# A change to a kernel

A Trainium2 kernel in raw Bass. Each change is traced through the code before it is run; then its result is given, and at the end why.

## The inputs

From the reference program:

~~~python
D_MODEL = 1024
BATCH = 1
SEQ = 256
DEPTH = 2
HEAD_DIM = 64
A_HEADS = 8
A_KV = 2
B_HEADS = 8
B_KV = 2
C_HEADS = 16
D_FF = 2816
GRID_W = 64
Q_BLOCK = 128
WINDOW = 128
NA_KH = 8
NA_KW = 16
ROPE_THETA = 10000.0
EPS = 1e-6
EVEN_IN = (A_HEADS + 2 * A_KV + B_HEADS + 2 * B_KV) * HEAD_DIM
EVEN_OUT = (A_HEADS + B_HEADS) * HEAD_DIM
ODD_IN = 3 * C_HEADS * HEAD_DIM
ODD_OUT = C_HEADS * HEAD_DIM
NEG_INF = -1e30
DEPTH_2 = 1
N_ATTN_HEADS = 8
ATTN_HEAD_DIM = 64
ATTN_WIDTH = N_ATTN_HEADS * ATTN_HEAD_DIM
N_REC_HEADS = 4
REC_HEAD_DIM = 128
REC_WIDTH = N_REC_HEADS * REC_HEAD_DIM
D_MIX = ATTN_WIDTH + REC_WIDTH
IN_COLS = 3 * ATTN_WIDTH + N_ATTN_HEADS + 4 * REC_WIDTH
CONV_WIDTH = 3
FOX_BLOCK = 128
HGRN_CHUNK = 64
LN_EPS = 1e-5
RMS_EPS = 1e-6
DEEPNORM_ALPHA = (2.0 * DEPTH_2) ** 0.25
DEEPNORM_BETA = (8.0 * DEPTH_2) ** -0.25
_drawn_inputs = setup_inputs
def setup_inputs(seed=0):
    out = dict(first_inputs(seed))
    for name, value in second_inputs(seed + 1).items():
        if name != "x":
            out[name + "_2"] = value
    return out
def setup_inputs(seed=0):
    import zlib
    import numpy as np
    out = dict(_drawn_inputs(seed))
    spreads = {}
    factors = {'a_q_norm': 6.509,
     'a_k_norm': 7.196,
     'b_sink': 8.0,
     'c_rel_bias': 3.087,
     'fox_f_bias_2': 4.666,
     'fox_norm_g_2': 3.433,
     'hgrn_norm_g_2': 6.089,
     'ln_mix_b_2': 2.846,
     'conv_b_2': 8.0,
     'ln_ffn_b_2': 2.737}
    for name, (base, spread) in spreads.items():
        noise = np.random.default_rng([zlib.crc32(name.encode()), seed]).standard_normal(out[name].shape)
        drawn = base * np.exp(spread * noise) if base else spread * noise
        out[name] = __import__('jax').numpy.asarray(drawn.astype(out[name].dtype))
    for name, factor in factors.items():
        out[name] = (out[name] * factor).astype(out[name].dtype)
    return out
~~~

## The kernel

This version passes the check below. Parts that the changes do not touch are left out, as marked.

~~~python
from contextlib import ExitStack
import numpy as np
import concourse.bass as bass
from concourse import mybir
F32 = mybir.dt.float32
F32R = mybir.dt.float32r
I32 = mybir.dt.int32
U32 = mybir.dt.uint32
ACT = mybir.ActivationFunctionType
ALU = mybir.AluOpType
AX_X = mybir.AxisListType.X
P = 128
S = 256
TB = S // P
DM = 1024
# ... lines 16 to 18 left out
RING = 3
# ... lines 20 to 25 left out
HD = 64
SCALE = HD ** -0.5
GRID_W = 64
NA_KW = 16
REL_W = 2 * NA_KW - 1
REL_H = 15
# ... lines 32 to 36 left out
C_WIN = C_ROPE + 4 * TB * HD
# ... lines 38 to 54 left out
    rope = [np.concatenate([cr, cr, cc, cc], 1), np.concatenate([-sr, sr, -sc, sc], 1),
            np.concatenate([c1, c1], 1), np.concatenate([-s1, s1], 1)]
    for n, r in enumerate(rope):
        for tb in range(TB):
# ... lines 59 to 61 left out
    for tb in range(TB):
# ... lines 63 to 66 left out
    first = np.clip(c - NA_KW // 2, 0, GRID_W - NA_KW)
# ... lines 68 to 78 left out
def build(nc, io, out):
    ctx = ExitStack()
    with ctx:
# ... lines 82 to 87 left out
        def sem(name):
            return ctx.enter_context(nc.semaphore(name))
# ... lines 90 to 109 left out
        ss = sb("ss", [P, 24])
        nt = sb("nt", [P, 4, 24])
        mx = sb("mx", [P, 16, 2])
        negm = sb("negm", [P, 16, 2])
# ... lines 114 to 116 left out
        sink = sb("sink", [P, 8])
        neg_sink = sb("neg_sink", [P, 8])
# ... lines 119 to 125 left out
        PS = ctx.enter_context(nc.psum_tensor("ps", [P, 8, 512], F32))
# ... lines 127 to 130 left out
        win_mask = consts[:, C_WIN:C_WIN + TB * S]
# ... lines 132 to 137 left out
        PJ = arena[:, 0:3072].rearrange("p (t n) -> p t n", t=TB)
        R = arena[:, 3072:5632].rearrange("p (t n) -> p t n", t=TB)
        rope_t1 = arena[:, 5632:6912].rearrange("p (b n) -> p b n", b=2)
        rope_t2 = arena[:, 6912:8192].rearrange("p (b n) -> p b n", b=2)
# ... lines 142 to 144 left out
        bias = arena[:, :].rearrange("p (h t k) -> p h t k", h=16, t=TB)
# ... lines 146 to 160 left out
        QK_hi = as_f32r("qk_hi", "qk_feat", [P, 16, S])
# ... lines 162 to 172 left out
        even_v_hi, even_v_lo = (V_hi[:, a, :].rearrange("p (m h w d) -> p m h w d", h=2, w=2, d=HD) for a in range(2))
        even_v_src = PJ.rearrange("p t (b n) -> p (t b) n", b=2)[:, :, 640:768].rearrange("p m (h d) -> p m h d", d=HD)
# ... lines 175 to 199 left out
        first_unit, total = {}, 0
# ... lines 201 to 239 left out
        def load_unit(sp, n, src, view, i=0):
            slot = n % RING
            if n >= RING:
                sp.wait_ge(w_lo_ready, 3 * i + (n - RING + 1))
            sp.dma_start(view(raw[slot]), src).then_inc(w_landed[slot], 16)
# ... lines 245 to 252 left out
        def tok_src(w, half, col):
            return w[half * 512:(half + 1) * 512, col:col + 512].rearrange("(k p) n -> p k n", p=P)
# ... lines 255 to 261 left out
        def feat_unit(pe, n, bank, i=0, ready=None, between=None, parts=(0, 1)):
# ... lines 263 to 300 left out
        def tok_unit(pe, n, half, banks, ready=None, done=None, between=None, parts=(0, 1)):
# ... lines 302 to 319 left out
        def down_unit(pe, n, first, last_unit, i=0, between=None):
# ... lines 321 to 342 left out
        dlink = chain("dve_step")
        alink = chain("act_step")
        plink = chain("pool_step")
        def rsqrt(dve, x, n, out=None, done=None):
# ... lines 347 to 366 left out
            def __init__(self, at, second_unit, gain, banks, wides, lo_after, early_split=False):
                self.at, self.second_unit, self.banks, self.early_split = at, second_unit, banks, early_split
                self.gain, self.wides, self.lo_after = gain, wides, lo_after
# ... lines 370 to 387 left out
            def ready(self, pe, k):
                pe.wait_ge(self.lo, 16 * self.at + (5 + k if k < 4 else 9 + k))
# ... lines 390 to 403 left out
            def act(self, act):
                self.act_square(act, 0)
                for q in range(4):
                    self.act_hi(act, q)
                for q in range(1, 4):
                    self.act_square(act, q)
# ... lines 410 to 426 left out
            def dve(self, dve):
                if not self.early_split:
                    split_lo(dve, self.second_unit)
                self.dve_rs(dve)
# ... lines 431 to 449 left out
            def __init__(self, at, second_unit, src, banks=(0, 1, 2, 3)):
                self.at, self.banks, self.second_unit, self.src = at, banks, second_unit, src
            def quarters(self, half):
                return [(q, tb, h) for q, (tb, h) in enumerate(QUARTERS) if half is None or h == half]
            def pe(self, pe, half=None):
                for q, tb, half in self.quarters(half):
                    pe.wait_ge(self.normed, self.at * 4 + q + 1)
                    if self.banks[q] in self.banks[:q]:
                        pe.wait_ge(self.lo, self.at * 4 + q - 1)
                    for k in range(4):
                        kk = 4 * half + k
                        m = pe.transpose(PS[:, self.banks[q], k * P:(k + 1) * P], self.src[:, tb, kk * P:(kk + 1) * P], ident)
                    m.then_inc(self.turned, 1)
            def ready(self, pe, k):
                if k in (0, 4):
                    pe.wait_ge(self.lo, self.at * 4 + (2 if k == 0 else 4))
            def act(self, act, half=None):
                for q, tb, half in self.quarters(half):
                    act.wait_ge(self.turned, self.at * 4 + q + 1)
                    act.activation(h_hi[:, 4 * half:4 * half + 4, tb * P:(tb + 1) * P],
                                   PS[:, self.banks[q], :].rearrange("p (k t) -> p k t", k=4), ACT.Copy)\
                       .then_inc(self.hi, 1)
            def dve(self, dve, half=None):
                for q, tb, half in self.quarters(half):
                    dve.wait_ge(self.hi, self.at * 4 + q + 1)
                    o = h_lo[:, 4 * half:4 * half + 4, tb * P:(tb + 1) * P]
                    h = h_hi[:, 4 * half:4 * half + 4, tb * P:(tb + 1) * P].bitcast(F32)
                    dve.tensor_tensor(o, PS[:, self.banks[q], :].rearrange("p (k t) -> p k t", k=4), h, ALU.subtract)\
                       .then_inc(self.lo, 1)
                if self.second_unit is not None:
                    split_lo(dve, self.second_unit)
        class Ffn:
# ... lines 482 to 487 left out
            def __init__(self, at, name, wg, wu, wd, norm, after, conv=False):
                self.u0, self.b = first_unit[name], at * FF_STEPS
                self.wg, self.wu, self.wd, self.norm, self.conv = wg, wu, wd, norm, conv
                self.after, self.banks_before = after, 3 * at
                if conv:
                    self.tap2 = sem(name + "_tap2")
                    self.tap1 = sem(name + "_tap1")
                    self.a_conv = sem(name + "_a_conv")
                    self.u_conv = sem(name + "_u_conv")
# ... lines 497 to 540 left out
            def conv_tap2(self, act, which, i, at):
                act.wait_ge(w_released, self.u0 + 1 + which + at)
                dst = ffn_act if which == 0 else ffn_up
                for t in range(2):
                    tile = i * 2 + (22 * which + t)
                    m = act.activation(dst[:, t * S:(t + 1) * S], PS[:, which, t * S:(t + 1) * S], ACT.Identity,
                                       bias=convc[:, 3, bass.ds(tile, 1)], scale=convc[:, 2, bass.ds(tile, 1)])
# ... lines 548 to 564 left out
            def act_step(self, act, i, first):
# ... lines 566 to 591 left out
                hi = gu_last_hi if last else gu_hi[:, :, :]
                act.activation(hi, ffn_gu.rearrange("p (t s) -> p t s", t=2), ACT.Copy)\
                   .then_inc(self.guhi_done, 1)
            def act(self, act):
                self.act_step(act, 0, True)
                self.act_step(act, 1, False)
                with act.Fori(1, FF_STEPS - 2) as i:
                    self.act_step(act, i + 1, False)
                self.act_step(act, FF_STEPS - 1, False)
                split_hi(act, self.u0 + 3 * FF_STEPS + 1)
            def dve_step(self, dve, i, first):
# ... lines 603 to 633 left out
                hi, lo = (gu_last_hi, gu_last_lo) if last else (gu_hi[:, :, :], gu_lo[:, :, :])
                dve.tensor_tensor(lo, ffn_gu.rearrange("p (t s) -> p t s", t=2), hi.bitcast(F32), ALU.subtract)\
                   .then_inc(self.gulo_done, 1)
            def dve(self, dve, then=None, following=None):
# ... lines 638 to 641 left out
                for q, (tb, half) in enumerate(QUARTERS):
                    if q == 3:
                        dve.wait_ge(w_released, self.u0 + 3 * FF_STEPS)
# ... lines 645 to 652 left out
                    m.then_inc(self.after, 1)
                    if then is not None:
                        then(q, tb, half)
# ... lines 656 to 667 stand in the diff
                    following.pe_turn(pe, 0)
                    following.pe_turn(pe, 1)
                tok_unit(pe, self.u0 + j, half, self.banks[c], ready=self.ready if c == 0 else None,
                         done=out_bank_done if half else None, between=None if following is None else turns)
                if following is not None:
                    following.pe_turn(pe, 2)
            def act(self, act, j):
                split_hi(act, self.u0 + j + LOOKAHEAD)
            def dve(self, dve, j, then=None, following=None):
# ... lines 677 to 681 left out
                for tb in range(TB):
                    if tb == 0:
                        dve.wait_ge(out_bank_done, self.done_before + c + 1)
                    else:
                        dve.wait_ge(w_released, self.u0 + j + 1)
# ... lines 687 to 697 left out
        class Proj:
            class Feat:
                def __init__(self, col, bank, free, out, lo=None, scaled=None):
                    self.col, self.bank, self.free, self.out, self.lo = col, bank, free, out, lo
                    self.scaled = scaled
            class Tok:
                def __init__(self, col, bank, free, out, lo=None):
                    self.col, self.bank, self.free, self.out, self.lo = col, bank, free, out, lo
            def __init__(self, name, w, norm, chunks):
# ... lines 707 to 718 left out
            def sp(self, sp):
# ... lines 720 to 724 left out
            def wait_read(self, eng, chunks):
                eng.wait_ge(self.act_out, chunks)
                eng.wait_ge(self.dve_out, chunks)
                if self.late and self.feats(chunks):
                    eng.wait_ge(self.lo_out, self.feats(chunks))
# ... lines 730 to 736 left out
            def pe(self, pe, n, parts=(0, 1)):
                _, chunk, j = self.units[n]
# ... lines 739 to 741 left out
                ready = self.norm.ready if n < 2 and j == n else None
                def turn(pe):
# ... lines 744 to 758 left out
            def act(self, act, n, split=True):
# ... lines 760 to 766 left out
                src = self.sums(chunk)
# ... lines 768 to 781 left out
            def dve(self, dve, n, split=True):
# ... lines 783 to 788 left out
                src = self.sums(chunk)
                if self.late and isinstance(chunk, Proj.Feat):
                    self.norm.wait_wide(dve)
                    self.norm.scale(dve, chunk.scaled, src).then_inc(self.dve_out, 1)
# ... lines 793 to 804 left out
                if chunk.lo is not None:
                    dve.tensor_tensor(chunk.lo, src, chunk.out.bitcast(F32), ALU.subtract).then_inc(self.dve_out, 1)
                else:
                    dve.tensor_copy(chunk.out[:, 1, :], src[:, 1, :]).then_inc(self.dve_out, 1)
            def pool(self, pool, n):
                c, chunk, _ = self.units[n]
                if isinstance(chunk, Proj.Feat):
                    pool.wait_ge(self.act_out, c + 1)
# ... lines 813 to 819 stand in the diff
                self.pairs_at = {s: pair for pair, s in enumerate(out_steps)}
                self.values_after, self.by_pool = {}, by_pool
                self.causal, self.rows_reversed, self.inputs_free = causal, rows_reversed, inputs_free
# ... lines 823 to 827 left out
                self.turned = sem(name + "_turned")
# ... lines 829 to 831 left out
                self.hi = sem(name + "_hi")
# ... lines 833 to 845 left out
            def pe_turn(self, pe, g):
# ... lines 847 to 850 left out
                bank, _, _, _ = self.pt(g)
# ... lines 852 to 856 left out
            def pe_values(self, pe, g):
                pe.wait_ge(self.pt_lo_ready, g + 1)
                _, hi, lo, _ = self.pt(g)
# ... lines 860 to 865 left out
                else:
                    bank = self.out_banks[g // 2]
# ... lines 868 to 875 left out
            def pe(self, pe, s):
                if not self.causal and 3 <= s <= self.n + 2:
                    self.pe_turn(pe, s - 3)
                if s < self.n:
                    self.pe_scores(pe, s)
                if 5 <= s <= self.n + 4:
                    self.pe_values(pe, s - 5)
                if self.causal and 3 <= s <= self.n + 2:
                    self.pe_turn(pe, s - 3)
            def dve_max(self, dve, g):
                dve.wait_ge(self.scores, g + 1)
                b = self.bias(g)
                if b is None:
                    dlink(dve, dve.tensor_reduce(mx[:, g, :], PS[:, g % 2, :].rearrange("p (t k) -> p t k", t=TB),
                                                 AX_X, ALU.max))
                    dve.tensor_scalar(negm[:, g, :], mx[:, g, :], -SCALE, None, ALU.mult).then_inc(self.max_ready, 1)
# ... lines 892 to 894 left out
                for tb, (at, n, ab) in enumerate(self.spans()):
# ... lines 896 to 899 left out
                        o, i = (z.rearrange("p (a k) -> p a k", k=GRID_W) for z in (o, i))
                    to = mx if self.has_sink(g) else negm
# ... lines 902 to 908 stand in the diff
            def act_exp(self, act, g):
                act.wait_ge(self.max_ready, g + 1)
                if g >= 2:
                    act.wait_ge(self.turned, g - 1)
# ... lines 913 to 915 left out
                for tb, (at, n, _) in enumerate(self.spans()):
                    src = PS[:, g % 2, at:at + n] if raw_scores else s_sb[:, g % 2, at:at + n]
# ... lines 918 to 925 left out
            def scale(self, eng, g):
                eng.wait_ge(self.inverse, g + 1)
                for tb in range(TB):
                    p = p_sb[:, g % 2, tb * S:(tb + 1) * S]
# ... lines 930 to 936 stand in the diff
                if g >= 2:
                    act.wait_ge(self.out_ready, g - 1)
                bank, hi, _, n = self.pt(g)
                act.activation(hi[:, 0:n], bank[:, 0:n], ACT.Copy).then_inc(self.pt_hi_ready, 1)
            def dve_turned(self, dve, g):
                dve.wait_ge(self.pt_hi_ready, g + 1)
                bank, hi, lo, n = self.pt(g)
# ... lines 944 to 947 left out
            def halves(self, pair):
                for a in range(2):
                    rows = slice(a * HD, (a + 1) * HD)
                    yield rows, PS[rows, self.out_banks[pair], a * S:(a + 1) * S]
            def act(self, act, s):
# ... lines 953 to 957 left out
                if pair is not None:
                    if self.inputs_free is not None and pair == 0:
                        act.wait_ge(w_released, self.inputs_free)
                    act.wait_ge(self.out_ready, 2 * pair + 2)
                    for rows, src in self.halves(pair):
                        m = act.activation(h_hi[rows, pair, :], src, ACT.Copy)
                    m.then_inc(self.hi, 1)
# ... lines 965 to 971 stand in the diff
                if s < self.n:
                    self.dve_max(dve, s)
                pair = self.pair_of(s - 1)
                if pair is not None:
                    dve.wait_ge(self.hi, pair + 1)
                    for rows, src in self.halves(pair):
                        m = dve.tensor_tensor(h_lo[rows, pair, :], src, h_hi[rows, pair, :].bitcast(F32), ALU.subtract)
                    m.then_inc(self.lo, 1)
            def ready(self, pe, k):
# ... lines 981 to 1027 stand in the diff
                t2 = rope_t2[:, buf, :].rearrange("p (h d) -> p h d", d=HD)
                w = 16 if br == 0 else 32
# ... lines 1030 to 1046 left out
            def tables(self, pool):
                pool.wait_ge(self.const, 32)
                for tb in range(TB):
                    for part in range(2):
                        pool.tensor_tensor(gain_cos[:, tb, part], rope_tab(0, tb), qk_gain[:, part], ALU.mult)
                        for half in range(2):
                            o, z = (y.rearrange("p (g a w) -> p g a w", a=2, w=16)[:, :, half, :]
                                    for y in (gain_sin[:, tb, part], rope_tab(1, tb)))
                            g = qk_gain[:, part].rearrange("p (g a w) -> p g a w", a=2, w=16)[:, :, 1 - half, :]
# ... lines 1056 to 1113 stand in the diff
                dve.wait_ge(ready, q + 1)
                dve.bn_stats(bn[:, tb, half, :], X[:, tb, half * 512:(half + 1) * 512]).then_inc(stats_done, 1)
            return stats
        def layer_norm(dve, at, g, b, rows_in, done):
# ... lines 1118 to 1124 left out
            for tb, half in QUARTERS:
# ... lines 1126 to 1128 left out
                dve.scalar_tensor_tensor(x, x, ss[:, tb:tb + 1], b[:, f], ALU.mult, ALU.add).then_inc(done, 1)
        class FinalNorms:
            def __init__(self):
                self.square = sem("final_square")
            def act(self, act):
                for q, (tb, half) in enumerate(QUARTERS):
                    act.wait_ge(final_x, q + 1)
                    act.activation(T[:, 2 * q:2 * q + 2, :], X[:, tb, half * 512:(half + 1) * 512].rearrange(
                        "p (a s) -> p a s", a=2), ACT.Square, scale=1.0 / 32.0,
                        accum_out=ss[:, 2 * half + tb:2 * half + tb + 1]).then_inc(self.square, 1)
# ... lines 1139 to 1163 left out
        class FoxGates:
            def __init__(self):
                self.wf_in = sem("fox_wf_in")
                self.t_ready = sem("fox_t_ready")
                self.f_done = sem("fox_f_done")
                self.f_chain = sem("fox_f_chain")
                self.c_ready = sem("fox_c_ready")
                self.c_turned = sem("fox_c_turned")
                self.cq_ready = sem("fox_cq_ready")
                self.c_wide = sem("fox_c_wide")
                self.bias_done = sem("fox_bias_done")
# ... lines 1175 to 1217 left out
        class Recurrence:
            def __init__(self, proj):
# ... lines 1220 to 1362 left out
            def dve_level_read(self, dve, n):
# ... lines 1364 to 1369 left out
                src = PS[:, 3, :].rearrange("p (b c w) -> p b c w", b=8, w=m)
# ... lines 1371 to 1384 left out
        class RecOut:
            def __init__(self, att, rec, norm):
                self.att, self.rec, self.norm = att, rec, norm
                self.fox_read = sem("mix_fox_read")
                self.gained = sem("mix_gained")
                self.rec_square = sem("mix_rec_square")
            def pool(self, pool):
                pool.wait_ge(gain_in, 16 * 2)
                pool.wait_ge(self.rec.gate_ready, 1)
                for tb in range(TB):
                    m = pool.tensor_tensor(hg_gate[:, tb, :], hg_gate[:, tb, :], rowvec[:, 1, 512:1024], ALU.mult)
                m.then_inc(self.gained, 1)
# ... lines 1397 to 1419 left out
            def act(self, act):
                sq = arena[:, 5120:6144].rearrange("p (t n) -> p t n", t=TB)
                for tb in range(TB):
                    act.wait_ge(self.rec.o_done, tb + 1)
                    act.activation(sq[:, tb, :], PS[:, tb, :], ACT.Square).then_inc(self.rec_square, 1)
# ... lines 1425 to 1433 left out
            def dve(self, dve):
                dve.wait_ge(self.gained, 1)
                for tb in range(TB):
                    x = XN[:, tb, 512:1024]
                    dlink(dve, dve.tensor_tensor(x.rearrange("p (h d) -> p h d", d=P),
                                                 PS[:, tb, :].rearrange("p (h d) -> p h d", d=P),
                                                 ss[:, 16 + tb * 4:20 + tb * 4].unsqueeze(2).to_broadcast([P, 4, P]),
                                                 ALU.mult))
                    dve.tensor_tensor(x, x, hg_gate[:, tb, :], ALU.mult).then_inc(self.norm.normed, 1)
# ... lines 1443 to 1446 left out
        n_ffn2_0 = LateNorm(2, first_unit["ffn2_0"] + 1, 32, wides=2, **after_out)
# ... lines 1448 to 1461 left out
        def even_q(g, tb):
            return even_slot(g, 5 * (g // 8) + g % 4, slice(tb * P, (tb + 1) * P))
        def even_k(g):
            return even_slot(g, 5 * (g // 8) + 4, slice(0, S))
        def even_v(g, kb):
            br, h = divmod(g, 8)
            return [z[:, 2 * kb + br, h // 4].rearrange("p w d -> p (w d)") for z in (even_v_hi, even_v_lo)]
        def odd_slot(g, slot, tokens):
            rows = slice((g % 2) * HD, (g % 2 + 1) * HD)
            return QK_hi[rows, slot, tokens], odd_lo(slice(slot, slot + 1))[rows, 0, tokens]
# ... lines 1472 to 1486 stand in the diff
                            lambda g, kb: (V_hi[:, kb, g * HD:(g + 1) * HD], fox_v_lo[:, kb, g * HD:(g + 1) * HD]),
# ... lines 1488 to 1495 stand in the diff
            return Feat((first // 8) * DM + j * 256, bank, free, QK_hi[:, at, :], odd_lo(at), odd_scaled(at))
        def odd_v(c, bank, free):
            f = slice(c * 512, (c + 1) * 512)
            return Tok(2 * DM + c * 512, bank, free, V_hi[:, :, f], odd_v_lo[:, :, f])
        odd_in = Proj("odd_in", io["odd_w_qkv"][0], n_mix_1,
                      [odd_qk(0, 0, 6, 0), odd_qk(8, 0, 7, 0), odd_qk(0, 1, 6, 1), odd_qk(8, 1, 7, 2), odd_v(0, 4, 0),
                       odd_qk(0, 2, 6, 3), odd_qk(8, 2, 7, 4), odd_qk(0, 3, 6, 6), odd_qk(8, 3, 7, 7), odd_v(1, 6, (8, 9))])
        att_odd.values_after[4] = lambda pe: odd_in.wait_read(pe, 10)
        def rec_feat(col, j, bank, free, slot, lo=None):
# ... lines 1505 to 1508 left out
        rec_in = Proj("rec_in", io["w_in_2"][0], n_emb,
                      [rec_feat(FR, 0, 6, 0, 12), rec_feat(FR, 1, 7, 0, 12),
# ... lines 1511 to 1513 left out
                       rec_feat(QA, 1, 6, 7, 0, fox_q_lo), rec_feat(KA, 1, 7, 7, 4, fox_k_lo), Tok(IR, 6, 9, V[:, :, 512:1024]),
                       Tok(GR, 6, 10, hg_gate)])
        fox = FoxGates()
# ... lines 1517 to 1523 stand in the diff
        ffn2_1 = Ffn(3, "ffn2_1", io["ffn2_w_gate"][1], io["ffn2_w_up"][1], io["ffn2_w_down"][1], n_ffn2_1, final_x)
        rec_proj = OutProj("rec_out", io["w_o_2"][0], n_gated.ready, mixed_x, 2, ((4, 5), (6, 7)), alpha=ALPHA)
        w_up = io["w_up_2"][0]
# ... lines 1527 to 1538 stand in the diff
        ODD += att(9, 15) + [("out", 0)] + att(15, 19) + [("out", 1)] + att(19, 23) + [("out", 2), ("out", 3)]
        ODD_NEEDS = {0: 2, 4: 4, 5: 5, 8: 7, 12: 9}
        REC = [("unit", 0), ("unit", 1), ("unit", 2), ("fox_gates", 0), ("fox_z", 0), ("fox_chain", 0), ("gates", 0),
# ... lines 1542 to 1572 left out
        def _(sp):
# ... lines 1574 to 1589 left out
            for q, (tb, half) in enumerate(QUARTERS):
                sp.wait_ge(out_x, q + 1)
                f = slice(half * 512, (half + 1) * 512)
                sp.dma_start(out[0, tb * P:(tb + 1) * P, f], X[:, tb, f]).then_inc(out_stored, 16)
            sp.wait_ge(out_stored, 16 * 4)
        @block.gpsimd
        def _(pool):
            def load_rel(part):
                for b in range(2):
                    src = bass.AP(tensor=io["c_rel_bias"].tensor, offset=8 * part * REL_H * REL_W + (5 - b) * REL_W - 48,
# ... lines 1600 to 1606 left out
            pool.dma_start(consts[:, P:], io["consts"][:, P:C_SEL]).then_inc(consts_in, 16)
            pool.dma_start(conv_rows[:, 0:3, :], io["conv_w_2"][0].rearrange("a (k n) -> k a n", n=P)).then_inc(rows_in, 16)
            pool.dma_start(conv_rows[:, 3, :], io["conv_b_2"][0].rearrange("(k n) -> k n", n=P)).then_inc(rows_in, 16)
            pool.dma_start(sink[:, :], io["b_sink"][0].partition_broadcast(P)).then_inc(sink_in, 16)
            pool.dma_start(fbias[:, :], io["fox_f_bias_2"][0].rearrange("(h a) -> h a", a=1)).then_inc(sink_in, 16)
            pool.dma_start(qk_gain[:, 0], io["a_q_norm"][0].partition_broadcast(P)).then_inc(even_turn.const, 16)
# ... lines 1613 to 1620 stand in the diff
                    load_rel(part)
                pool.wait_ge(bias_in, 16 * 2 * (part + 1))
                plink(pool, pool.tensor_scalar(rel_rows[:, :], rel_rows[:, :], 8.0, None, ALU.mult))
# ... lines 1624 to 1639 left out
            pool.dma_start(rowvec[:, 0, :], io["final_norm"].partition_broadcast(P)).then_inc(vec_in, 16)
            pool.dma_start(rowvec[:, 1, :], io["ln_emb_g_2"].partition_broadcast(P)).then_inc(vec_in, 16)
            pool.dma_start(V[:, 0, :], io["ln_emb_b_2"].partition_broadcast(P)).then_inc(vec_in, 16)
# ... lines 1643 to 1651 left out
            pool.dma_start(rowvec[:, 1, 512:1024], io["hgrn_norm_g_2"][0].partition_broadcast(P)).then_inc(gain_in, 16)
            rec_out.pool(pool)
            pool.wait_ge(att_fox.out_ready, 8)
            pool.dma_start(rowvec[:, 0, :], io["ln_mix_g_2"][0].partition_broadcast(P)).then_inc(vec2_in, 16)
            pool.wait_ge(n_gated.normed, 2 * 4)
            pool.dma_start(rowvec[:, 1, :], io["ln_mix_b_2"][0].partition_broadcast(P)).then_inc(vec2_in, 16)
            pool.wait_ge(n_conv.normed, 3 * 4)
            pool.dma_start(rowvec[:, 0, :], io["ln_ffn_g_2"][0].partition_broadcast(P)).then_inc(vec3_in, 16)
            pool.dma_start(rowvec[:, 1, :], io["ln_ffn_b_2"][0].partition_broadcast(P)).then_inc(vec3_in, 16)
            pool.wait_ge(vec3_in, 32)
        @block.scalar
        def _(act):
# ... lines 1664 to 1670 left out
                n_ffn1_0.act_square(act, q)
            ffn1_0.act(act)
# ... lines 1673 to 1683 stand in the diff
                elif what == "att":
                    att_even.act(act, n)
# ... lines 1686 to 1733 left out
        def _(dve):
# ... lines 1735 to 1743 left out
            ffn1_0.dve(dve, following=n_mix_0)
            n_mix_0.dve(dve)
# ... lines 1746 to 1752 stand in the diff
                    dve.tensor_copy(convc[:, :, :], PS[:, 2, 0:176].rearrange("p (a k) -> p a k", a=4))\
# ... lines 1754 to 1761 stand in the diff
                    att_even.dve(dve, n)
                elif what == "out":
                    even_out.dve(dve, n, following=n_ffn2_0)
# ... lines 1765 to 1824 left out
        def _(pe):
# ... lines 1826 to 1829 left out
                n_ffn1_0.pe_turn(pe, q)
            ffn1_0.pe(pe, following=n_mix_0)
# ... lines 1832 to 1837 stand in the diff
                        m = pe.transpose(PS[:, 2, 44 * a:44 * (a + 1)], conv_rows[:, a, :],
                                         consts[0:44, C_IDENT:C_IDENT + 44])
# ... lines 1840 to 1842 left out
                elif what == "att":
                    if n in (0, 8):
                        even_turn.ready(pe, n // 8)
                    if n == 5:
                        pe.wait_ge(even_turn.v_lo, 2)
                    att_even.pe(pe, n)
                    if n == 0:
# ... lines 1850 to 1857 stand in the diff
            ffn1_1.pe(pe, following=n_mix_1)
            for what, n in ODD:
                if what == "unit":
                    odd_in.pe(pe, n)
                elif what == "att":
                    if n in ODD_NEEDS:
                        odd_in.wait_read(pe, ODD_NEEDS[n])
# ... lines 1865 to 1911 left out
def kernel(**inputs):
# ... lines 1913 to 1917 left out
    arrays, io = {}, {}
    for name in _INS + ["consts"]:
# ... lines 1920 to 1926 left out
        io[name] = nc.dram_tensor(f"in_{name}_dram", a.shape, _mybir.dt.from_np(a.dtype), kind="ExternalInput").ap()
# ... lines 1928 to 1931 left out
~~~

## The check

Each version is built for the chip and then run in the instruction-level simulator with its race detector on. The run must end, and the outputs must be finite and agree with the reference within bounds. A version can fail by a data race, a semaphore race, a deadlock, NaN or inf, wrong values, a read of memory that it has not written, or a refusal by the build. The simulator fills memory that was never written with NaN and refuses most reads of bytes that still belong to an earlier tile.

## Change 1, to the kernel above

~~~diff
--- before.py
+++ after.py
@@ -656,12 +656,12 @@
                     if following is not None:
                         following.dve_after(dve, q)
         class OutProj:
-            def __init__(self, name, w, ready, after, at, banks, alpha=None):
+            def __init__(self, name, w, ready, after, at, banks, alpha=None, halves=(0, 1)):
                 self.u0, self.w, self.ready, self.after, self.alpha = first_unit[name], w, ready, after, alpha
-                self.done_before, self.banks = 2 * at, banks
+                self.done_before, self.banks, self.halves = 2 * at, banks, halves
             def sp(self, sp):
                 for j in range(4):
-                    load_unit(sp, self.u0 + j, tok_src(self.w, j // 2, (j % 2) * 512), tok_view)
+                    load_unit(sp, self.u0 + j, tok_src(self.w, self.halves[j // 2], (j % 2) * 512), tok_view)
             def pe(self, pe, j, following=None):
                 half, c = divmod(j, 2)
                 def turns(pe):
@@ -813,7 +813,7 @@
                     pool.tensor_tensor(chunk.lo, chunk.scaled, chunk.out.bitcast(F32), ALU.subtract)\
                         .then_inc(self.lo_out, 1)
         class Attention:
-            def __init__(self, name, heads, q, k, v, bias, pt_banks, out_steps=range(7, 23, 2), out_banks=(4, 5) * 4, by_pool=False, sink_of=None, causal=False,
+            def __init__(self, name, heads, q, k, v, bias, pt_banks, out_steps=range(7, 23, 2), out_banks=(4, 5) * 4, by_pool=lambda g: False, sink_of=None, causal=False,
                          rows_reversed=False, inputs_free=None):
                 self.n, self.q, self.k, self.v, self.bias = heads, q, k, v, bias
                 self.pt_banks, self.out_banks, self.sink_of = pt_banks, out_banks, sink_of
@@ -902,7 +902,7 @@
                     m = dve.tensor_tensor_reduce(o, i, bb, -SCALE, 3e38, ALU.add, ALU.min, to[:, g, tb:tb + 1])
                 if self.has_sink(g):
                     dlink(dve, m)
-                    m = dve.tensor_scalar(negm[:, g, :], mx[:, g, :], neg_sink[:, g - 8:g - 7], None, ALU.min)
+                    m = dve.tensor_scalar(negm[:, g, :], mx[:, g, :], neg_sink[:, g % 8:g % 8 + 1], None, ALU.min)
                 m.then_inc(self.max_ready, 1)
             def has_sink(self, g):
                 return self.sink_of is not None and self.sink_of(g) is not None
@@ -930,7 +930,7 @@
                     m = eng.tensor_scalar(p, p, rinv[:, g, tb:tb + 1], None, ALU.mult)
                 m.then_inc(self.scaled, 1)
             def pool(self, pool, s):
-                if 2 <= s <= self.n + 1:
+                if 2 <= s <= self.n + 1 and self.by_pool(s - 2):
                     self.scale(pool, s - 2)
             def act_turned(self, act, g):
                 act.wait_ge(self.turned, g + 1)
@@ -965,7 +965,7 @@
             def dve(self, dve, s):
                 if 2 <= s <= self.n + 1:
                     self.dve_inverse(dve, s - 2)
-                    if not self.causal and not self.by_pool:
+                    if not self.causal and not self.by_pool(s - 2):
                         self.scale(dve, s - 2)
                 if 4 <= s <= self.n + 3:
                     self.dve_turned(dve, s - 4)
@@ -981,47 +981,49 @@
                 pe.wait_ge(self.lo, k + 1)
         class EvenTurn:
             BANKS = ((0, 1, 3), (6, 7, 6))
+            BRANCH = (1, 0)
             def __init__(self, proj):
                 self.proj = proj
-                self.rope = [sem("even_rope_a"), sem("even_rope_b")]
+                self.rope = [sem("even_rope_window"), sem("even_rope_axial")]
                 self.turned = sem("even_turned")
                 self.const = sem("even_const")
                 self.tables_ready = sem("even_tables")
                 self.squares = sem("even_squares")
-                self.rotated = sem("even_rotated")
+                self.roots = sem("even_roots")
                 self.v_hi = sem("even_v_hi")
                 self.v_lo = sem("even_v_lo")
                 self.act_read = sem("even_act_read")
                 self.dve_read = sem("even_dve_read")
-            def pe(self, pe, br):
-                if br == 1:
+            def pe(self, pe, o):
+                br = self.BRANCH[o]
+                if o == 1:
                     self.proj.wait_read(pe, 3)
-                pe.wait_ge(self.rope[br], TB)
+                pe.wait_ge(self.rope[o], TB)
                 for slot in range(5):
-                    bank = self.BANKS[br][slot // 2]
-                    if br == 1 and slot == 4:
+                    bank = self.BANKS[o][slot // 2]
+                    if o == 1 and slot == 4:
                         pe.wait_ge(self.dve_read, 3 + 1)
                     for tb in range(TB):
                         m = pe.transpose(PS[:, bank, (slot % 2) * S + tb * P:(slot % 2) * S + (tb + 1) * P],
                                          R[:, tb, br * 640 + slot * P:br * 640 + (slot + 1) * P], ident)
                     if slot % 2 or slot == 4:
                         m.then_inc(self.turned, 1)
-            def ready(self, pe, br):
-                pe.wait_ge(self.dve_read, 3 * br + 3)
-            def evac(self, eng, br, j):
+            def ready(self, pe, o):
+                pe.wait_ge(self.dve_read, 3 * o + 3)
+            def evac(self, eng, o, j):
                 w = 2 if j < 2 else 1
-                src = PS[:, self.BANKS[br][j], 0:w * S].rearrange("p (a s) -> p a s", a=w)
-                eng.wait_ge(self.turned, 3 * br + j + 1)
-                at = slice(5 * br + 2 * j, 5 * br + 2 * j + w)
+                src = PS[:, self.BANKS[o][j], 0:w * S].rearrange("p (a s) -> p a s", a=w)
+                eng.wait_ge(self.turned, 3 * o + j + 1)
+                at = slice(5 * self.BRANCH[o] + 2 * j, 5 * self.BRANCH[o] + 2 * j + w)
                 return QK_hi[:, at, :], even_lo(at), src
-            def act(self, act, br):
+            def act(self, act, o):
                 for j in range(3):
-                    hi, _, src = self.evac(act, br, j)
+                    hi, _, src = self.evac(act, o, j)
                     act.activation(hi, src, ACT.Copy).then_inc(self.act_read, 1)
-                if br == 0:
-                    self.proj.wait_read(act, 3)
-                    for twin in range(2):
-                        act.activation(even_v_hi[:, :, :, twin], even_v_src, ACT.Copy).then_inc(self.v_hi, 1)
+            def act_values(self, act):
+                self.proj.wait_read(act, 2)
+                for twin in range(2):
+                    act.activation(even_v_hi[:, :, :, twin], even_v_src, ACT.Copy).then_inc(self.v_hi, 1)
             def products(self, eng, link, br, tb, buf):
                 x = PJ[:, tb, 768 * br:768 * br + 640].rearrange("p (h d) -> p h d", d=HD)
                 t1 = rope_t1[:, buf, :].rearrange("p (h d) -> p h d", d=HD)
@@ -1056,58 +1058,52 @@
                             m = pool.tensor_tensor(o, z, g, ALU.mult)
                 m.then_inc(self.tables_ready, 1)
             def act_squares(self, act):
-                self.proj.wait_read(act, 2)
+                self.proj.wait_read(act, 3)
                 act.activation(R[:, :, 0:640], PJ[:, :, 0:640], ACT.Square).then_inc(self.squares, 1)
-            def dve_rotate(self, dve):
-                self.proj.wait_read(dve, 2)
-                dve.wait_ge(self.tables_ready, 1)
-                t1, t2 = self.products(dve, dlink, 0, 0, 0)
-                dlink(dve, dve.tensor_tensor(t1, t1, t2, ALU.add))
+            def window(self, eng, link, tb):
+                self.proj.wait_read(eng, 2)
+                eng.wait_ge(self.tables_ready, 1)
+                t1, t2 = self.products(eng, link, 1, tb, tb)
+                t1, t2, r = rope_t1[:, tb, :], rope_t2[:, tb, :], R[:, tb, 640:1280]
+                eng.tensor_tensor(r[:, 0:512].rearrange("p (s b d) -> p b s d", b=2, d=HD),
+                                  t1[:, 0:512].rearrange("p (b s d) -> p b s d", b=2, d=HD),
+                                  t2[:, 0:512].rearrange("p (b s d) -> p b s d", b=2, d=HD), ALU.add)
+                eng.tensor_tensor(r[:, 512:640], t1[:, 512:640], t2[:, 512:640], ALU.add).then_inc(self.rope[0], 1)
+            def dve_roots(self, dve):
                 dve.wait_ge(self.squares, 1)
                 for tb in range(TB):
                     m = dve.tensor_reduce(ss[:, tb * 10:(tb + 1) * 10],
                                           R[:, tb, 0:640].rearrange("p (h d) -> p h d", d=HD), AX_X, ALU.add)
                 dlink(dve, m)
                 dlink(dve, dve.tensor_scalar(ss[:, 0:20], ss[:, 0:20], 1.0 / HD, EPS_RMS, ALU.mult, ALU.add))
-                rsqrt(dve, ss[:, 0:20], 20)
-                for tb in range(TB):
-                    if tb:
-                        dve.wait_ge(self.rotated, 1)
-                    t1, r, rs = rope_t1[:, tb, :], R[:, tb, 0:640], ss[:, tb * 10:(tb + 1) * 10]
-                    dve.tensor_tensor(r[:, 0:512].rearrange("p (s b d) -> p s b d", b=2, d=HD),
-                                      t1[:, 0:512].rearrange("p (b s d) -> p s b d", b=2, d=HD),
-                                      rs[:, 0:8].rearrange("p (b s) -> p s b", b=2).unsqueeze(3).to_broadcast([P, 4, 2, HD]),
-                                      ALU.mult)
-                    dve.tensor_tensor(r[:, 512:640].rearrange("p (h d) -> p h d", d=HD),
-                                      t1[:, 512:640].rearrange("p (h d) -> p h d", d=HD),
-                                      rs[:, 8:10].unsqueeze(2).to_broadcast([P, 2, HD]), ALU.mult)\
-                       .then_inc(self.rope[0], 1)
-            def pool(self, pool):
-                self.proj.wait_read(pool, 2)
-                pool.wait_ge(self.tables_ready, 1)
-                t1, t2 = self.products(pool, plink, 0, 1, 1)
-                pool.tensor_tensor(t1, t1, t2, ALU.add).then_inc(self.rotated, 1)
+                rsqrt(dve, ss[:, 0:20], 20, done=self.roots)
+            def pool_axial(self, pool):
                 self.proj.wait_read(pool, 3)
                 pool.wait_ge(self.rope[0], TB)
                 for tb in range(TB):
-                    if tb:
-                        pool.wait_ge(self.rope[1], tb)
-                    self.products(pool, plink, 1, tb, 1)
-                    t1, t2, r = rope_t1[:, 1, :], rope_t2[:, 1, :], R[:, tb, 640:1280]
-                    pool.tensor_tensor(r[:, 0:512].rearrange("p (s b d) -> p b s d", b=2, d=HD),
-                                       t1[:, 0:512].rearrange("p (b s d) -> p b s d", b=2, d=HD),
-                                       t2[:, 0:512].rearrange("p (b s d) -> p b s d", b=2, d=HD), ALU.add)
-                    pool.tensor_tensor(r[:, 512:640], t1[:, 512:640], t2[:, 512:640], ALU.add).then_inc(self.rope[1], 1)
-            def dve(self, dve, br):
+                    t1, t2 = self.products(pool, plink, 0, tb, tb)
+                    plink(pool, pool.tensor_tensor(t1, t1, t2, ALU.add))
+                pool.wait_ge(self.roots, 1)
+                for tb in range(TB):
+                    t1, r, rs = rope_t1[:, tb, :], R[:, tb, 0:640], ss[:, tb * 10:(tb + 1) * 10]
+                    pool.tensor_tensor(r[:, 0:512].rearrange("p (s b d) -> p s b d", b=2, d=HD),
+                                       t1[:, 0:512].rearrange("p (b s d) -> p s b d", b=2, d=HD),
+                                       rs[:, 0:8].rearrange("p (b s) -> p s b", b=2).unsqueeze(3).to_broadcast([P, 4, 2, HD]),
+                                       ALU.mult)
+                    pool.tensor_tensor(r[:, 512:640].rearrange("p (h d) -> p h d", d=HD),
+                                       t1[:, 512:640].rearrange("p (h d) -> p h d", d=HD),
+                                       rs[:, 8:10].unsqueeze(2).to_broadcast([P, 2, HD]), ALU.mult)\
+                        .then_inc(self.rope[1], 1)
+            def dve(self, dve, o):
                 for j in range(3):
-                    hi, lo, src = self.evac(dve, br, j)
-                    dve.wait_ge(self.act_read, 3 * br + j + 1)
+                    hi, lo, src = self.evac(dve, o, j)
+                    dve.wait_ge(self.act_read, 3 * o + j + 1)
                     dve.tensor_tensor(lo, src, hi.bitcast(F32), ALU.subtract).then_inc(self.dve_read, 1)
-                if br == 0:
-                    for twin in range(2):
-                        dve.wait_ge(self.v_hi, twin + 1)
-                        dve.tensor_tensor(even_v_lo[:, :, :, twin], even_v_src, even_v_hi[:, :, :, twin].bitcast(F32),
-                                          ALU.subtract).then_inc(self.v_lo, 1)
+            def dve_values(self, dve):
+                for twin in range(2):
+                    dve.wait_ge(self.v_hi, twin + 1)
+                    dve.tensor_tensor(even_v_lo[:, :, :, twin], even_v_src, even_v_hi[:, :, :, twin].bitcast(F32),
+                                      ALU.subtract).then_inc(self.v_lo, 1)
         stats_done = sem("stats_done")
         def stats_of(dve, ready):
             def stats(q, tb, half):
@@ -1472,15 +1468,18 @@
         def fox_part(g, slot, lo, tokens):
             rows = slice((g % 2) * HD, (g % 2 + 1) * HD)
             return QK_hi[rows, slot + g // 2, tokens], lo[rows, g // 2, tokens]
-        att_even = Attention("att_even", 16, even_q, even_k, even_v, lambda g: None if g < 8 else win_mask,
-                             (2, 3),
-                             sink_of=lambda g: None if g < 8 else sink[:, g - 8:g - 7])
+        def even_head(g):
+            return (g + 8) % 16
+        att_even = Attention("att_even", 16, lambda g, tb: even_q(even_head(g), tb), lambda g: even_k(even_head(g)),
+                             lambda g, kb: even_v(even_head(g), kb), lambda g: win_mask if g < 8 else None,
+                             (2, 3), by_pool=lambda g: g >= 8,
+                             sink_of=lambda g: sink[:, g:g + 1] if g < 8 else None)
         att_odd = Attention("att_odd", 16,
                             lambda g, tb: odd_slot(g, g // 2, slice(tb * P, (tb + 1) * P)),
                             lambda g: odd_slot(g, 8 + g // 2, slice(0, S)),
                             lambda g, kb: [z[:, kb, g // 2 * P:(g // 2 + 1) * P] for z in (V_hi, odd_v_lo)],
                             lambda g: bias_flat[:, g], (2, 3), out_steps=(9, 10, 11, 13, 15, 17, 19, 21),
-                            out_banks=(4, 5, 6, 7, 4, 5, 4, 5), by_pool=True, rows_reversed=True, inputs_free=first_unit["odd_in"] + 12)
+                            out_banks=(4, 5, 6, 7, 4, 5, 4, 5), by_pool=lambda g: True, rows_reversed=True, inputs_free=first_unit["odd_in"] + 12)
         att_fox = Attention("att_fox", 8,
                             lambda g, tb: fox_part(g, 0, fox_q_lo, slice(tb * P, (tb + 1) * P)),
                             lambda g: fox_part(g, 4, fox_k_lo, slice(0, S)),
@@ -1488,8 +1487,8 @@
                             lambda g: fox_bias[g], (2, 2), causal=True)
         Feat, Tok = Proj.Feat, Proj.Tok
         even_in = Proj("even_in", io["even_w_in"][0], n_mix_0,
-                       [Tok(0, 6, 0, PJ[:, :, 0:512]), Tok(512, 4, 0, PJ[:, :, 512:1024]),
-                        Tok(1024, 6, 1, PJ[:, :, 1024:1536])])
+                       [Tok(1024, 6, 0, PJ[:, :, 1024:1536]), Tok(512, 4, 0, PJ[:, :, 512:1024]),
+                        Tok(0, 6, 1, PJ[:, :, 0:512])])
         even_turn = EvenTurn(even_in)
         def odd_qk(first, j, bank, free):
             at = slice(first + 2 * j, first + 2 * j + 2)
@@ -1517,7 +1516,7 @@
         rec = Recurrence(rec_in)
         rec_out = RecOut(att_fox, rec, n_gated)
         ffn1_0 = Ffn(0, "ffn1_0", io["ffn1_w_gate"][0], io["ffn1_w_up"][0], io["ffn1_w_down"][0], n_ffn1_0, n_mix_0.x_ready)
-        even_out = OutProj("even_out", io["even_w_out"][0], att_even.ready, n_ffn2_0.x_ready, 0, ((6, 7), (0, 1)))
+        even_out = OutProj("even_out", io["even_w_out"][0], att_even.ready, n_ffn2_0.x_ready, 0, ((6, 7), (0, 1)), halves=(1, 0))
         ffn2_0 = Ffn(1, "ffn2_0", io["ffn2_w_gate"][0], io["ffn2_w_up"][0], io["ffn2_w_down"][0], n_ffn2_0, n_ffn1_1.x_ready)
         ffn1_1 = Ffn(2, "ffn1_1", io["ffn1_w_gate"][1], io["ffn1_w_up"][1], io["ffn1_w_down"][1], n_ffn1_1, n_mix_1.x_ready)
         odd_out = OutProj("odd_out", io["odd_w_out"][0], att_odd.ready, n_ffn2_1.x_ready, 1, ((6, 7), (0, 1)))
@@ -1527,12 +1526,13 @@
         conv_ffn = Ffn(4, "conv_ffn", w_up[:, 0:FF], w_up[:, FF:2 * FF], io["w_down_2"][0], n_conv, conv_x, conv=True)
         def keep_warm(pe, count):
             for n in range(count):
-                pe.matmul(PS[:, 7, :], QK_hi[:, n % 5, 0:P], QK_hi[:, 0:2, :], start=True, stop=True)
+                pe.matmul(PS[:, 7, :], QK_hi[:, 5 + n % 5, 0:P], QK_hi[:, 5:7, :], start=True, stop=True)
         def att(first, end):
             return [("att", s) for s in range(first, end)]
-        EVEN = [("unit", n) for n in range(3)] + [("rows", 0), ("unit", 3), ("rotate", 0), ("unit", 4), ("unit", 5), ("turn", 0)] \
-            + att(0, 7) + [("turn", 1)] + att(7, 8) + [("split", 0)] + att(8, 9) + [("split", 1)] + att(9, 16) \
-            + [("out", 0)] + att(16, 19) + [("out", 1)] + att(19, 23) + [("out", 2), ("out", 3)]
+        EVEN = [("unit", n) for n in range(3)] + [("rows", 0), ("unit", 3), ("window", 0), ("values", 0), ("split", 0),
+                ("unit", 4), ("first", 5), ("turn", 0), ("second", 5), ("squares", 0)] \
+            + att(0, 3) + [("split", 1), ("roots", 0)] + att(3, 7) + [("turn", 1)] + att(7, 14) + [("out", 0)] \
+            + att(14, 19) + [("out", 1)] + att(19, 23) + [("out", 2), ("out", 3)]
         ODD = [("unit", n) for n in range(3)]
         for s in range(9):
             ODD += [("att", s), ("unit", 3 + s)]
@@ -1613,8 +1613,11 @@
             pool.dma_start(qk_gain[:, 1], io["a_k_norm"][0].partition_broadcast(P)).then_inc(even_turn.const, 16)
             pool.wait_ge(consts_in, 16)
             even_turn.tables(pool)
-            even_turn.pool(pool)
             load_rel(0)
+            even_turn.window(pool, plink, 1)
+            even_turn.pool_axial(pool)
+            for s in range(23):
+                att_even.pool(pool, s)
             pool.wait_ge(att_even.out_ready, 16)
             for part in range(2):
                 if part:
@@ -1673,11 +1676,13 @@
             n_mix_0.act(act)
             act.wait_ge(sink_in, 32)
             for what, n in EVEN:
-                if what == "unit":
+                if what in ("unit", "second"):
                     even_in.act(act, n, split=n < 4)
                 elif what == "split":
                     split_hi(act, even_out.u0 + n)
-                elif what == "rotate":
+                elif what == "values":
+                    even_turn.act_values(act)
+                elif what == "squares":
                     even_turn.act_squares(act)
                 elif what == "turn":
                     even_turn.act(act, n)
@@ -1746,7 +1751,7 @@
             dve.wait_ge(sink_in, 32)
             dlink(dve, dve.tensor_scalar(neg_sink[:, :], sink[:, :], -1.0, None, ALU.mult))
             for what, n in EVEN:
-                if what == "unit":
+                if what in ("unit", "second"):
                     even_in.dve(dve, n, split=n < 4)
                 elif what == "rows":
                     dve.wait_ge(rows_turned, 1)
@@ -1754,8 +1759,12 @@
                         .then_inc(cols_ready, 1)
                 elif what == "split":
                     split_lo(dve, even_out.u0 + n)
-                elif what == "rotate":
-                    even_turn.dve_rotate(dve)
+                elif what == "window":
+                    even_turn.window(dve, dlink, 0)
+                elif what == "values":
+                    even_turn.dve_values(dve)
+                elif what == "roots":
+                    even_turn.dve_roots(dve)
                 elif what == "turn":
                     even_turn.dve(dve, n)
                 elif what == "att":
@@ -1832,6 +1841,10 @@
             for what, n in EVEN:
                 if what == "unit":
                     even_in.pe(pe, n)
+                elif what == "first":
+                    even_in.pe(pe, n, (0,))
+                elif what == "second":
+                    even_in.pe(pe, n, (1,))
                 elif what == "rows":
                     pe.wait_ge(rows_in, 16 * 2)
                     for a in range(4):
@@ -1850,8 +1863,8 @@
                         even_in.wait_read(pe, 3)
                     if n < 7:
                         keep_warm(pe, 16 if n == 0 else 4)
-                    elif 8 <= n < 16:
-                        keep_warm(pe, 3)
+                    elif 8 <= n < 14:
+                        keep_warm(pe, 2)
                 elif what == "out":
                     even_out.pe(pe, n, following=n_ffn2_0 if n == 3 else None)
             ffn2_0.pe(pe, following=n_ffn1_1)
~~~

### Trace

1. The diff, hunk by hunk.
 - `OutProj` gains `halves`; its loads use row block `halves[j // 2]`.
 - `Attention.by_pool` becomes a function of g. The sink column becomes `g % 8`. `pool` and `dve` share `scale` through it.
 - `EvenTurn` is indexed by order o with `BRANCH = (1, 0)`: the window branch goes first, in banks 0, 1, 3, and the axial branch second, in banks 6, 7, 6. `rotated` goes and `roots` comes. The values are split off.
 - `window` runs on DVE for tb 0 and on Pool for tb 1. `pool_axial` does the axial branch.
 - `att_even` is remapped by `even_head(g) = (g + 8) % 16`. The `even_in` chunks are reordered to 1024, 512, 0.
 - `even_out` gets `halves=(1, 0)`. `keep_warm` reads QK_hi slots 5 to 9.
 - `EVEN` is rescheduled; `("out", 0)` moves from after step 15 to after step 13. The engine loops get new names.

2. Do the reordered chunks cover the early reads? Units 0 to 3 fill PJ columns 1024:1536 and 512:1024. `window` reads 768:1408, and `even_v_src` reads 640:768 and 1408:1536. Both lie inside those two chunks, and `self.proj.wait_read(eng, 2)` or `wait_read(act, 2)` stands in front. The axial squares read 0:640 behind `wait_read(act, 3)`. Coverage is complete.

3. Rope scratch: DVE uses buffer 0 and Pool buffer 1 in `window`. `pool_axial` reuses both, but only after `pool.wait_ge(self.rope[0], TB)`, the two final adds. Those adds are each the last readers of t1 and t2 on their engines. `R[:, tb, 0:640]` holds squares until DVE reduces them. Pool overwrites it after `pool.wait_ge(self.roots, 1)`, at the end of `rsqrt`. The value of `ss` is then ready as well. Nothing is left unordered in the printed lines.

4. Who writes QK_hi slots 5:10 before `keep_warm` reads them? `evac` for o=0 gives `at = slice(5 * 1 + 2 * j, ...)`, slots 5 to 9. PE at step 0 runs `even_turn.ready(pe, 0)`, dve_read at least 3, which follows the three ACT writes. Bank 7 is also an `even_in` bank for chunk 2; `even_in.wait_read(pe, 3)` at n == 0 precedes the warm matmuls. At n=8, `ready(pe, 1)` demands dve_read 6, so the bank 7 copies of turn 1 are done before the warm matmuls resume.

5. Could `scaled` be met by the wrong increments, now that DVE serves g<8 and Pool g>=8? Pool's `scale(8)` waits `inverse` >= 9. DVE emits `dve_inverse(8)` at step 10, after `scale(7)` at step 9, and the VectorE queue is strict FIFO. The counts stay in order.

6. Does the head remap agree with the weights? Pairs 0 to 3 now hold heads 8 to 15, the B heads. These belong to rows 512:1024 of the output weight. Output units 0 and 1 have half 0 and read `w` block `halves[0] = 1`, rows 512:1024. Pairs 4 to 7 use block 0. The sink is `sink[:, g:g + 1]` for g<8 and neg_sink column `g % 8`, which agree.

7. Now the move of `("out", 0)`. PE issues steps 7 to 13, then `even_out.pe(pe, 0)`, then step 14. Unit 0 has `half, c = divmod(0, 2)`, so (0, 0), and it passes `ready=self.ready if c == 0`. Here that is `att_even.ready`, whose line is `pe.wait_ge(self.lo, k + 1)`. The unit's contraction is 512 rows, h blocks 0 to 3, so its last block needs `lo` >= 4, pair 3. When is that raised?

8. `out_steps=range(7, 23, 2)` gives `pairs_at` 7:0, 9:1, 11:2, 13:3. DVE writes h_lo for `self.pair_of(s - 1)`, so pair 3 falls at DVE step 14. The body of `pair_of` is left out, but a plain lookup fits the ends: pair 7 at 21, its DVE half at 22, the last step in the list.

9. What must DVE pass before that write in step 14? The order printed is: `dve_inverse(12)`; no DVE scale, since `by_pool(12)` is true; `dve_turned(10)`; then `if s < self.n: self.dve_max(dve, s)`; only then the pair block. With n=16, s=14 runs `dve_max(14)`, whose first line is `dve.wait_ge(self.scores, g + 1)`, scores >= 15.

10. Who raises `scores` to 15? `pe_scores(pe, 14)` runs inside `att_even.pe(pe, 14)`, because `if s < self.n: self.pe_scores(pe, s)`. That stands after `("out", 0)` in the PE list. PE after step 13 has issued scores for g=0 to 13, so the count stops at 14.

11. Can anything break the circle? PE sits at `lo` >= 4 with `lo` at 3 (pair 2 was done at DVE step 12). DVE sits at `scores` >= 15 with 14. DVE's own queue is strict FIFO, so the pair subtract cannot pass the waiting max. PE reorder covers only weight loads pulled ahead of matmuls, as the Trainium skill's TensorE page states, and matmuls stay in program order. No other engine increments `lo` or `scores` in the printed lines. The old position, after step 15, had scores 15 and 16 issued before this wait. ODD's list, `att(9, 15)` then `("out", 0)`, issues step 14 first too, with pair 3 likewise at 13.

12. Could `("out", 0)` on ACT or DVE matter earlier? Their entries for half 0 include splits of later weights whose details are left out; the circle does not need them. The tail is unaffected: `("out", 1)` comes after step 18, with pairs 0 to 3 already written.

13. Weighing: chunk coverage, scratch reuse, the head mapping and the shared `scaled` count hold on the printed lines. The one fault is certain on every schedule, given the plain reading of `pair_of` and of the four-block `tok_unit`: PE waits for pair 3's low part, and DVE cannot reach it without scores that PE issues later. The forecast is a hang in the even attention around step 14, before any output is stored.

Verdict before the run: it deadlocks (chance of passing: 7 in 100).

### Result

The version deadlocked.

~~~text
DeadlockException: Deadlock detected!
simulate(): machine quiescent with 57 timeline(s) still parked — deadlock:
  core 0 I-130: parked on SemWait { wait: SyncWait { sync_type: semaphore, id: 104, ant_name: Some("w_lo_ready"), wait_mode: sem_ge_imm, wait_value: Some(43), wait_reg: None }, receive_overhead_ns: 0 }
  core 0 I-2318: parked on SemWait { wait: SyncWait { sync_type: semaphore, id: 139, ant_name: Some("att_even_scores"), wait_mode: sem_ge_imm, wait_value: Some(15), wait_reg: None }, receive_overhead_ns: 7 }
  core 0 I-4606: parked on SemWait { wait: SyncWait { sync_type: semaphore, id: 149, ant_name: Some("att_even_lo"), wait_mode: sem_ge_imm, wait_value: Some(4), wait_reg: None }, receive_overhead_ns: 29 }
[cut]
~~~

## Trying a fix

Steps 7 to 11 found it: I-4606, att_even_lo at wait_value 4, is PE's unit 0, and I-2318, att_even_scores at 15, is `dve_max(14)`. PE must issue attention step 14 before `("out", 0)`; moving only that entry keeps the reordering.

~~~diff
--- before.py
+++ after.py
@@ -1532,6 +1532,6 @@
         EVEN = [("unit", n) for n in range(3)] + [("rows", 0), ("unit", 3), ("window", 0), ("values", 0), ("split", 0),
                 ("unit", 4), ("first", 5), ("turn", 0), ("second", 5), ("squares", 0)] \
-            + att(0, 3) + [("split", 1), ("roots", 0)] + att(3, 7) + [("turn", 1)] + att(7, 14) + [("out", 0)] \
-            + att(14, 19) + [("out", 1)] + att(19, 23) + [("out", 2), ("out", 3)]
+            + att(0, 3) + [("split", 1), ("roots", 0)] + att(3, 7) + [("turn", 1)] + att(7, 15) + [("out", 0)] \
+            + att(15, 19) + [("out", 1)] + att(19, 23) + [("out", 2), ("out", 3)]
         ODD = [("unit", n) for n in range(3)]
         for s in range(9):
~~~

With step 14 ahead of unit 0, PE raises `scores` to 15, DVE passes `dve_max(14)` and writes pair 3, so `lo` reaches 4. `keep_warm` still ends before step 14, so bank 7 stays free of it once unit 0 accumulates there. The counts are unchanged. The remaining risk is a race or wrong value later in the kernel that the hang hid, above all in the head remap and the output halves, which hold on the printed lines. Chance of passing: 86 in 100.

The patched version passed the check.

The pass confirms that step 14 ahead of unit 0 ends the hang; the patch cures it, and the patched version was not run on a chip. It gives up one step of the earlier start. The cause's "PE must issue attention step 14" holds only for DVE's printed order: putting the pair block ahead of `dve_max` is another place to mend, likely enough. The message prints the wait for 4; that it stands in unit 0 rests on the left-out `tok_unit`.

## Why change 1 failed

The rule comes from the code's own waits: a unit may stand in PE's list only behind the PE instructions that DVE needs before it can raise the count the unit waits on. Before the change, `att(9, 16)` in front of `("out", 0)` protected these lines. A chip would hang too (not run): the Trainium skill's TensorE page keeps matmuls in program order, and its PSUM page makes the VectorE queue strict FIFO.

The trace in hindsight. Steps 7 to 11 decided it, and step 9 is the hinge: inside DVE step 14 the max comes before the pair block.

The message prints only the wanted values; the standing counts, 3 for `lo` and 14 for scores, come from the code and fit them.

Step 8 guessed the left-out body of `pair_of`, and step 7 took from the left-out `tok_unit` that unit 0 calls `ready` up to k = 3; the four blocks of 128 rows are in the printed `tok_src`. The wait values and the pass fit both readings. Step 3 leaned on the left-out body of `rsqrt`, and step 12 left the splits open. The patched version keeps the scratch, head mapping and `keep_warm` lines unchanged, so the check found no fault in them.

To carry over. When a unit is moved earlier in a step list that several engines walk, find which step of the other engine raises the semaphore it waits on. Then check whether that engine must first pass, in that step or an earlier one, a wait that only later instructions of the moved unit's engine can meet, directly or through a third engine.
